# A change to a kernel

A Trainium2 kernel in raw Bass. Each change is traced through the code before it is run; then its result is given, and at the end why.

## The inputs

From the reference program:

~~~python
D_MODEL = 1024
BATCH = 1
SEQ = 256
DEPTH = 1
DEC_BATCH = 1
DEC_SEQ = 1024
PAST_LEN = 512
GRID_W = 64
D_A = D_MODEL
A_GROUPS = 4
A_CHUNK = 128
D_B = D_MODEL
POOL_WINDOWS = (2, 4, 8, 16)
B_GROUPS = len(POOL_WINDOWS)
B_GW = D_B // B_GROUPS
RET_HEADS = 4
RET_DV = D_MODEL // RET_HEADS
RET_DK = RET_DV // 2
RET_CHUNK = 128
PEER_HEADS = 8
PEER_NKEYS = 128
PEER_EXPERTS = PEER_NKEYS * PEER_NKEYS
PEER_DKEY = 256
PEER_TOPK = 16
PEER_BLOCK = 128
N_BRANCH = 3
EPS = 1e-6
IN_SPLITS = (D_A, D_A, D_B, RET_HEADS * RET_DK, RET_HEADS * RET_DK, RET_HEADS * RET_DV,
             RET_HEADS * RET_DV, RET_HEADS * RET_DV, N_BRANCH * D_MODEL)
IN_COLS = sum(IN_SPLITS)
IN_OFFSETS = tuple(int(o) for o in np.cumsum(IN_SPLITS)[:-1])
kernel_name = 'hybrid_gmlp_pool_retention_peer_flow_step'
_drawn_inputs = setup_inputs
def setup_inputs(seed: int = 0) -> dict:
    key = jax.random.key(seed)
    ks = jax.random.split(key, 21)
    f32 = jnp.float32
    nrm = lambda k, shape, s: jax.random.normal(k, shape, f32) * s
    base_logit = jnp.log(2.0 ** (5.0 + jnp.arange(RET_HEADS, dtype=f32)) - 1.0)
    return {
        'x_prompt': nrm(ks[0], (BATCH, SEQ, D_MODEL), 1.0),
        'x_sample': nrm(ks[1], (DEC_BATCH, DEC_SEQ, D_MODEL), 1.0),
        'state_ret': nrm(ks[2], (DEC_BATCH, DEPTH, 2, RET_HEADS, RET_DK, RET_DV), 1.0),
        'c': nrm(ks[3], (DEC_BATCH, D_MODEL), 1.0),
        'c_ctx': nrm(ks[4], (D_MODEL,), 1.0),
        'w_mod': nrm(ks[5], (DEPTH, D_MODEL, 6 * D_MODEL), 0.5 * D_MODEL ** -0.5),
        'b_mod': nrm(ks[6], (DEPTH, 6 * D_MODEL), 0.01),
        'norm_g': 1.0 + nrm(ks[7], (DEPTH, 2, D_MODEL), 0.02),
        'w_in': nrm(ks[8], (DEPTH, D_MODEL, IN_COLS), D_MODEL ** -0.5),
        'w_out': nrm(ks[9], (DEPTH, D_MODEL, D_MODEL), D_MODEL ** -0.5),
        'gmlp_ws': nrm(ks[10], (DEPTH, A_GROUPS, A_CHUNK, A_CHUNK), 0.5 * A_CHUNK ** -0.5),
        'gmlp_b': 1.0 + nrm(ks[11], (DEPTH, A_GROUPS, A_CHUNK), 0.02),
        'gmlp_ln_g': 1.0 + nrm(ks[12], (DEPTH, D_A), 0.02),
        'pool_w': nrm(ks[13], (DEPTH, B_GROUPS, B_GW, B_GW), B_GW ** -0.5),
        'pool_scale': 1.0 + nrm(ks[14], (DEPTH, D_B), 0.02),
        'ret_decay': base_logit[None, None, :] + nrm(ks[15], (DEPTH, 2, RET_HEADS), 0.1),
        'peer_wq': nrm(ks[16], (DEPTH, D_MODEL, PEER_HEADS * PEER_DKEY), D_MODEL ** -0.5),
        'peer_subkeys': nrm(ks[17], (DEPTH, PEER_HEADS, 2, PEER_NKEYS, PEER_DKEY // 2), (PEER_DKEY // 2) ** -0.5),
        'peer_u': nrm(ks[18], (DEPTH, PEER_EXPERTS, D_MODEL), D_MODEL ** -0.5),
        'peer_v': nrm(ks[19], (DEPTH, PEER_EXPERTS, D_MODEL), 0.5),
        'final_norm_g': 1.0 + nrm(ks[20], (D_MODEL,), 0.02),
    }
def setup_inputs(seed=0):
    import zlib
    import numpy as np
    out = dict(_drawn_inputs(seed))
    spreads = {}
    factors = {'gmlp_b': 200.0,
     'gmlp_ln_g': 200.0,
     'pool_scale': 140.678,
     'final_norm_g': 26.975,
     'state_ret': 23.272,
     'peer_wq': 5.366,
     'peer_subkeys': 5.408,
     'peer_u': 6.06,
     'peer_v': 5.387}
    for name, (base, spread) in spreads.items():
        noise = np.random.default_rng([zlib.crc32(name.encode()), seed]).standard_normal(out[name].shape)
        drawn = base * np.exp(spread * noise) if base else spread * noise
        out[name] = __import__('jax').numpy.asarray(drawn.astype(out[name].dtype))
    for name, factor in factors.items():
        out[name] = (out[name] * factor).astype(out[name].dtype)
    return out
~~~

## The kernel

This version passes the check below. Parts that the changes do not touch are left out, as marked.

~~~python
from contextlib import ExitStack
from dataclasses import dataclass
import numpy as np
import concourse.bass as bass
from concourse import mybir
ALU = mybir.AluOpType
ACT = mybir.ActivationFunctionType
AX = mybir.AxisListType
F32 = mybir.dt.float32
U32 = mybir.dt.uint32
P = 128
D = 1024
KD = D // P
CTX = 256
LAT = 1024
T = CTX + LAT
NC = T // P
CC = CTX // P
# ... lines 19 to 22 left out
GW = D // G
HEADS = 4
DK = 128
DV = 256
PH = 8
NK = 128
TOP = 16
UW = 512
# ... lines 31 to 36 stand in the diff
LHS = 8
KEEP = 6
ROWS = P
NR = NC * ROWS
ACT_LAG, PE_LAG = 1, 3
# ... lines 42 to 51 stand in the diff
    return ((at[:, None] >= at[None, :] - a) & (at[:, None] <= at[None, :] + b)).astype(np.float64)
def pool_constants():
# ... lines 54 to 68 left out
    first, last = half * rows // 2 - a, (half + 1) * rows // 2 - 1 + b
# ... lines 70 to 77 left out
    pair, g, qq = rr // 32, rr // 16 % 2, rr % 16
# ... lines 79 to 87 left out
class Event:
# ... lines 89 to 102 left out
    y: int = -1
    e: int = -1
# ... lines 105 to 116 stand in the diff
    def add(self, kind, n=0, unit=None, unit_tiles=None, pe=0.0, act=0.0, dve=0.0, **kw):
        ev = Event(kind, n=n, t=self.tiles if n else -1, cost=(pe, act, dve), **kw)
        if unit is not None:
            if not self.units or self.units[-1] != unit:
                self.units.append(unit)
                ev.first = True
            ev.u = len(self.units) - 1
            self.last[ev.u] = self.tiles + (unit_tiles or n) - 1
        self.tiles += n
        self.front.append(ev)
        return ev
    def norm(self, ev):
        ev.q, self.norms = self.norms, self.norms + 1
    def square(self, ev):
        ev.s, self.squares = self.squares, self.squares + 1
    def gate(self, ev):
        ev.x, self.gates = self.gates, self.gates + 1
    def silu(self, ev):
        ev.y, self.silus = self.silus, self.silus + 1
    def takes(self, ev, what):
        ev.e = len(self.ins)
        self.ins.append(what)
    def hs(self, p):
        ev = self.add("hs", i=p, act=2.6, dve=2.6)
        self.norm(ev)
        self.square(ev)
    def ht(self, p):
# ... lines 144 to 149 stand in the diff
        segs = max(1, nch // 4)
        for h in range(HEADS):
# ... lines 152 to 163 stand in the diff
                self.at["kt", G_, h, it] = ev.t
                self.at["sc", G_, h, it] = ev.t + 1
            def second(it):
                ev = self.add("sB", 2, g=G_, h=h, i=it, z=self.states, pe=2.8, act=1.4, dve=1.0)
                self.states += 1
                self.at["o", G_, h, it] = ev.t
# ... lines 170 to 184 stand in the diff
            for i in range(nch):
                ev = self.add("z", 1, ("wz", j, G_), g=G_, i=i, j=j, pe=7.0, act=.6)
                self.at["z", G_, j, i] = ev.t
            if G_ and j:
                self.add("gin", g=0)
            todo = [(g, half) for g in (2 * j, 2 * j + 1) for half in range(2 if G_ else 1)]
            for n, (g, half) in enumerate(todo):
                unit = ("mlat", g, half) if G_ else ("mctx",)
                for b in range(2 if G_ else 1):
# ... lines 194 to 196 left out
                    if n and b == 0:
# ... lines 198 to 203 stand in the diff
        self.pools += n
        self.at["pw", G_, step] = ev.t + n - 1
    def group(self, k):
        cs = GROUPS[k]
# ... lines 208 to 213 left out
        ev = self.add("ln1", g=k, dve=.5)
# ... lines 215 to 264 left out
        def h2c(i):
# ... lines 266 to 268 left out
        for i in range(n + 2):
            if i < n:
                h2a(i)
            if 1 <= i <= n:
# ... lines 273 to 317 stand in the diff
        for e, n in enumerate(takes):
            k = self.front[n].g
# ... lines 320 to 323 left out
    def merge(self):
# ... lines 325 to 327 left out
        for k, cs in enumerate(GROUPS):
# ... lines 329 to 335 left out
        self.loaded, self.tail, self.x_at, self.gt_at, row = set(), [], 0, 0, 0
        for n, ev in enumerate(self.front):
            self.events.append(ev)
            self.spare(row, n + 1)
# ... lines 340 to 348 stand in the diff
            self.events.append(ev)
# ... lines 350 to 377 left out
        self.eng, self.sem, self.n = eng, sem, 0
    def step(self, ins):
        self.n += 1
        return ins.then_inc(self.sem, 1)
# ... lines 382 to 384 left out
    def link(self, ins):
        self.step(ins)
        self.settle()
def build(nc, a):
    plan = Plan()
    units, last, at, ins = plan.units, plan.last, plan.at, plan.ins
    with ExitStack() as ctx:
        def sb(name, shape, dt=F32):
            return ctx.enter_context(nc.sbuf_tensor(name, shape, dt))
        def sem(name):
            return ctx.enter_context(nc.semaphore(name))
        slots = sb("slots", [P, SLOTS, 2 * D])
        ring = sb("ring", [P, 2, KD * UW])
        arena = sb("arena", [P, 14848])
        def view(at0, n, text=None, **kw):
            v = arena[:, at0:at0 + n]
            return v.rearrange(text, **kw) if text else v
        def unit(u):
            return ring[:, u % 2, :].rearrange("p (k n) -> p k n", k=KD)
        width = [len(cs) * P for cs in STAGES]
# ... lines 405 to 412 stand in the diff
        zb = [view(0, 4 * w, "p (c d) -> p c d", d=UW) for w in width]
        S = view(12 * D, D, "p (r b d) -> p r b d", r=2, b=2)
        m8h = view(13 * D, UW)
        pw = view(13 * D + UW, D, "p (g b n) -> p g b n", g=2, b=2)
        A = view(0, 3 * D, "p (c d) -> p c d", c=3)
# ... lines 418 to 424 left out
        qp = view(10 * D, 2 * UW, "p (b n) -> p b n", b=2)
        qpT = view(11 * D, 2 * UW, "p (b n) -> p b n", b=2)
# ... lines 427 to 433 stand in the diff
        qd = tmp[:, 2, :].rearrange("p (b r n) -> p b r n", b=2, r=2)
# ... lines 435 to 439 left out
        fold = sb("fold", [P, HALF])
# ... lines 441 to 448 left out
        dots = sb("dots", [P, LHS])
# ... lines 450 to 456 stand in the diff
        s1 = sb("s1", [P, KD, 2])
        pk = sb("pk", [P, 2, 4, KD])
# ... lines 459 to 475 left out
        tv = sb("tv", [P, 2, TOP])
        ti = sb("ti", [P, 2, TOP], U32)
        tf = sb("tf", [P, 2, TOP])
        rest = sb("rest", [P, NK])
# ... lines 480 to 493 left out
        def bank(t):
            return ps[:, 2 + t % BANKS, :]
        hTd = nc.dram_tensor("hT_scratch", [NC, P, KD, P], F32, kind="Internal").ap()
# ... lines 497 to 500 left out
        m8d = nc.dram_tensor("mask_scratch", [HEADS, P, UW], F32, kind="Internal").ap()
        modd = nc.dram_tensor("mod_scratch", [8, D], F32, kind="Internal").ap()
# ... lines 503 to 509 stand in the diff
        full = [sem(f"full_{b}") for b in range(BANKS)]
        freed = [sem(f"freed_{b}") for b in range(BANKS)]
        unit_in = [sem(f"unit_in_{b}") for b in range(2)]
        x_in = [sem(f"x_in_{b}") for b in range(5)]
        x1_out = [sem(f"x1_out_{c}") for c in range(NC)]
        h2_out = [sem(f"h2_out_{c}") for c in range(NC)]
        o_out = [sem(f"o_out_{b}") for b in range(INS)]
        pool_out = [sem(f"pool_out_{b}") for b in range(2)]
        in_in = [sem(f"in_in_{b}") for b in range(INS)]
        h2R_in = [sem(f"h2R_in_{b}") for b in range(2)]
        row_in = [sem(f"row_in_{b}") for b in range(SLOTS)]
        acc_free = [s["acc0_free"], s["acc1_free"]]
        def filled(eng, t):
            eng.wait_ge(full[t % BANKS], t // BANKS + 1)
        def emptied(eng, t):
            eng.wait_ge(freed[t % BANKS], t // BANKS + 1)
# ... lines 526 to 529 left out
        def before(G_, ctx_count, lat_count):
# ... lines 531 to 536 stand in the diff
        def _(sp):
            def load_unit(u):
# ... lines 539 to 541 left out
                dst, done = ring[:, u % 2, :], unit_in[u % 2]
                if what == "late":
                    for b in range(2):
                        sp.dma_start(dst[:, b * 2 * D:(b + 1) * 2 * D], a["wlate"][2 * n + b]).then_inc(done, 16)
# ... lines 546 to 553 left out
                else:
                    src = {"wmod": ("wmod", n), "head": ("whead", 2 * n), "head2": ("whead", 2 * n + 1),
                           "wz": ("wz", n), "wa": ("wa", n), "wgb": ("wgb", n), "wout": ("wout", n)}
                    name, row = src[what] if what != "mlat" else ("mlat", 2 * n + units[u][2])
                    sp.dma_start(dst, a[name][row]).then_inc(done, 16)
            def load_x(p):
# ... lines 560 to 595 stand in the diff
                    for r in range(2):
# ... lines 597 to 603 left out
                elif k == "z" and ev.i == 0:
                    if ev.j == 0:
# ... lines 606 to 612 stand in the diff
                    sp.dma_start(pw.rearrange("p g b n -> p (g b n)"), a["poolw"][:, ev.j * D:(ev.j + 1) * D]
                                 ).then_inc(s["pw_in"], 16)
                elif k == "pw":
                    for n in range(ev.n):
                        b = (ev.y + n) % 2
                        emptied(sp, ev.t + n)
                        for c2 in range(2):
                            c = c2 if ev.g == 0 else CC + 4 * ev.j + 2 * n + c2
                            sp.dma_start(yd[c][:, ev.i * GW:(ev.i + 1) * GW], inb[:, b, c2 * GW:(c2 + 1) * GW]
                                         ).then_inc(pool_out[b], 16)
# ... lines 623 to 630 stand in the diff
                            sp.wait_ge(x1_out[c], 16)
                        sp.wait_ge(s["h2_done"], BASE[g])
                    for i, c in enumerate(cs):
                        sp.dma_start(hTg(g)[:, :, i * P:(i + 1) * P], hTd[c]).then_inc(s["hg_in"], 16)
                elif k == "gln":
# ... lines 636 to 642 stand in the diff
                            sp.wait_ge(h2_out[c], 16)
                        filled(sp, at["h2c", GROUPS[g - 1][-1]])
# ... lines 645 to 647 left out
                elif k == "ln1":
                    g = ev.g
                    if g < 2:
# ... lines 651 to 657 stand in the diff
                elif k == "gmod":
                    sp.wait_ge(s["modd_out"], 16)
                    filled(sp, at["tr", ev.g])
                    for v in range(3):
                        row = 4 * of_latents(GROUPS[ev.g][0]) + v
                        sp.dma_start(gmod[:, v, :], modd[row:row + 1, :].to_broadcast([P, D])
                                     ).then_inc(s["gm_in"], 16)
# ... lines 665 to 682 left out
            sp.wait_ge(s["y_out"], 16 * NC)
        @block.gpsimd
        def _(pool):
            st = Steps(pool, s["pool_step"])
# ... lines 687 to 692 stand in the diff
            st.step(g.iota(relb, [[-1, P]], base=0, channel_multiplier=1,
# ... lines 694 to 705 left out
            st.step(g.affine_select(out=ident[:, :], in_=ident[:, :], compare_op=ALU.not_equal, fill=1.0,
                                    base=0, pattern=[[-1, P]], channel_multiplier=1))
            st.link(g.affine_select(out=fold[:, :], in_=fold[:, :], compare_op=ALU.not_equal, fill=1.0,
# ... lines 709 to 714 stand in the diff
            pool.sem_inc(s["pool_consts"], 1)
            pool.wait_ge(s["exps_done"], 1)
            for h in range(HEADS):
                st.step(g.affine_select(out=m8[:, h, 0:P], in_=m8[:, h, 0:P], compare_op=ALU.is_ge,
                                        fill=0.0, base=0, pattern=[[1, P]], channel_multiplier=-1))
                st.step(g.affine_select(out=m8[:, h, P:2 * P], in_=m8[:, h, P:2 * P], compare_op=ALU.is_ge,
                                        fill=0.0, base=0, pattern=[[-1, P]], channel_multiplier=1))
            st.settle()
            pool.sem_inc(s["mask_done"], 1)
            for R in range(NR):
# ... lines 725 to 738 stand in the diff
            A_ = nc.scalar.activation
            for dst, name in ((cond[:, :], "cond"), (bmod[:, :], "bmod"), (ng[:, :], "ng"),
                              (decay[:, :], "decay"), (bsp[:, :], "bsp"), (mix[:, :], "mix"),
# ... lines 742 to 748 stand in the diff
            A_(lg[:, 3, :], lg[:, 2, :], ACT.Ln).then_inc(s["lg_ln"], 1)
            eng.wait_ge(s["lg_done"], 1)
            eng.wait_ge(s["pool_consts"], 1)
# ... lines 752 to 782 left out
            for ev in plan.events:
# ... lines 784 to 818 left out
                elif k == "hs":
# ... lines 820 to 823 left out
                    A_(junk, xin[ev.i][:, 1, :], ACT.Square, accum_out=sqs[:, ev.s % 4, 1:2]
                       ).then_inc(s["sq_done"], 1)
# ... lines 826 to 832 stand in the diff
                    for b in range(2):
                        kk = 2 * ev.j + b
# ... lines 835 to 843 stand in the diff
                    if ev.h:
                        eng.wait_ge(s["sm_done"], scans_by(ev.g, ev.h))
                    dst = (qT if k == "hq" else kT)[ev.g]
                    A_(dst[:, ev.j * w:(ev.j + 1) * w], bank(t)[:, 0:w], ACT.Copy,
                       scale=1.0 if k == "hq" else float(DK ** -0.5)).then_inc(freed[t % BANKS], 1)
                elif k == "hv":
                    filled(eng, t)
                    A_(vv[ev.g][:, 2 * ev.j:2 * ev.j + 2, :], bank(t).rearrange("p (c d) -> p c d", c=2),
                       ACT.Copy).then_inc(freed[t % BANKS], 1)
# ... lines 853 to 932 left out
                elif k == "h2c":
                    for b in range(2):
                        filled(eng, t + b)
                        A_(h2T[:, ev.i, 4 * b:4 * b + 4, :], bank(t + b).rearrange("p (k n) -> p k n", k=4),
                           ACT.Copy).then_inc(freed[(t + b) % BANKS], 1)
                elif k == "wq":
                    m, pairs = ev.i, 4 * len(GROUPS[ev.g])
                    if m < pairs:
                        filled(eng, t)
                        A_(qp[:, m % 2, :], bank(t), ACT.Copy).then_inc(freed[t % BANKS], 1)
                    if 1 <= m <= pairs:
# ... lines 944 to 949 stand in the diff
                    exps(ev.z)
        @block.tensor
        def _(pe):
            mm, transpose = nc.tensor.matmul, nc.tensor.transpose
            def room(t):
                if t >= BANKS:
                    pe.wait_ge(freed[t % BANKS], t // BANKS)
            def group(out, pairs):
                for n, (lhsT, rhs) in enumerate(pairs):
                    done = mm(out, lhsT, rhs, start=n == 0, stop=n == len(pairs) - 1)
                return done
            def row(R):
                p, g2, _, _, _ = row_of(R)
                n = R % ROWS
                start, stop = n == 16 * g2, n == 96 + 16 * g2 + 15
                pe.wait_ge(s["w_done"], R + 1)
                if start and p:
# ... lines 967 to 973 stand in the diff
            for ev in plan.events:
                k, t = ev.kind, ev.t
# ... lines 976 to 979 left out
                if ev.first:
                    pe.wait_ge(unit_in[ev.u % 2], unit_count(ev.u))
# ... lines 982 to 998 stand in the diff
                    pe.wait_ge(s["pk_done"], 1)
                    transpose(bank(t)[0:HALF, 0:P], pk.rearrange("p j v b -> p (j v b)"),
                              ident[:, :]).then_inc(full[t % BANKS], 1)
                elif k == "ht":
                    room(t)
                    pe.wait_ge(s["x_done"], 5)
                    for n in range(4):
                        kk, c = 2 * ev.j + n // 2, n % 2
                        done = transpose(bank(t)[:, n * P:(n + 1) * P],
                                         xin[ev.i][:, c, kk * P:(kk + 1) * P], ident[:, :])
                    done.then_inc(full[t % BANKS], 1)
# ... lines 1010 to 1019 stand in the diff
                elif k == "hv":
                    room(t)
# ... lines 1022 to 1026 left out
                    done.then_inc(full[t % BANKS], 1)
# ... lines 1028 to 1086 left out
                elif k == "pw":
# ... lines 1088 to 1090 left out
                    for n in range(ev.n):
                        room(t + n)
                        for c2 in range(2):
                            pairs = []
                            for b in range(2):
# ... lines 1096 to 1099 left out
                                pairs.append((src, pw[:, ev.i % 2, b, :]))
                            done = group(bank(t + n)[:, c2 * GW:(c2 + 1) * GW], pairs)
# ... lines 1102 to 1109 stand in the diff
                    room(t)
                    w2 = ring[:, ev.u % 2, :].rearrange("p (m k n) -> p m k n", m=2, k=KD)
# ... lines 1112 to 1115 left out
                    done.then_inc(full[t % BANKS], 1)
# ... lines 1117 to 1181 left out
        def _(dve):
# ... lines 1183 to 1200 left out
            def mod_columns(t, first_block):
                filled(dve, t)
                v.tensor_tensor(mod[:, first_block:first_block + 4, :],
                                bank(t)[:, 0:8].rearrange("p (b j) -> p b j", b=4),
                                bmod[:, first_block:first_block + 4].unsqueeze(2).to_broadcast([P, 4, 2]),
                                ALU.add).then_inc(freed[t % BANKS], 1)
# ... lines 1207 to 1210 left out
            def inverse_roots(q, n):
                dve.wait_ge(s["std_done"], q + 1)
                st.link(v.reciprocal(rsts[:, q % 4, 0:n], stds[:, q % 4, 0:n]))
# ... lines 1214 to 1223 stand in the diff
            def top16(values, spare, out_v, out_i):
                st.link(v.max(out_v[:, 0:8], values))
                st.step(v.max_index(out_i[:, 0:8], out_v[:, 0:8], values))
                st.link(v.match_replace(spare, out_v[:, 0:8], values, LOWEST))
# ... lines 1228 to 1238 stand in the diff
                st.step(v.tensor_copy(tf[:, :, :], ti[:, :, :]))
# ... lines 1240 to 1243 left out
                v.tensor_scalar(nmax[:, b, hd:hd + 1], best[:, 0:1], -1.0, None, ALU.mult
                                ).then_inc(s["top_done"], 1)
            def experts(ev):
# ... lines 1247 to 1259 left out
                for g2 in range(2):
                    for i in range(2):
                        here = picked[g2 * HALF:(g2 + 1) * HALF, :, :].rearrange("p v (q i) -> p v i q", i=2)
                        done = v.scalar_tensor_tensor(
# ... lines 1264 to 1281 left out
            for ev in plan.events:
# ... lines 1283 to 1312 left out
                elif k == "hs":
# ... lines 1314 to 1316 left out
                    for c in range(2):
# ... lines 1318 to 1333 stand in the diff
                        st.step(v.tensor_scalar(pk[:, j, 0, :], mod[:, 16:24, j], 0.5, None, ALU.mult))
# ... lines 1335 to 1431 left out
                elif k == "mix":
                    dve.wait_ge(s["tmp_free"], at["ga", ev.g, 1, ev.i] + 1)
                    for j in range(2):
                        filled(dve, t + j)
                        for b in range(2):
                            g2 = 2 * j + b
                            dst = A[:, ev.i, g2 * GW:(g2 + 1) * GW]
                            done = v.scalar_tensor_tensor(out=dst, in0=bank(t + j)[:, b * GW:(b + 1) * GW],
# ... lines 1440 to 1445 left out
                elif k == "rg":
# ... lines 1447 to 1452 left out
                    for r in range(2):
                        part = slice(r * DV, (r + 1) * DV)
                        done = v.scalar_tensor_tensor(out=o[:, part], in0=o[:, part],
# ... lines 1456 to 1502 left out
                    v.tensor_tensor(h, h, gmod[:, 2, :], ALU.add).then_inc(s["h2_done"], 1)
# ... lines 1504 to 1536 left out
        at = gm0 + 2 * D + h * DV
# ... lines 1538 to 1584 left out
~~~

## The check

Each version is built for the chip and then run in the instruction-level simulator with its race detector on. The run must end, and the outputs must be finite and agree with the reference within bounds. A version can fail by a data race, a semaphore race, a deadlock, NaN or inf, wrong values, a read of memory that it has not written, or a refusal by the build. The simulator fills memory that was never written with NaN and refuses most reads of bytes that still belong to an earlier tile. The race detector takes semaphore waits and drains, with what follows from them, as order. Queue order serves between TensorE's matmuls and transposes, except in the row-tile case below; on another engine it does not order a compute instruction's write after an earlier compute instruction's read, whatever the distance. It also counts as data races, when nothing orders them, two engines on one PSUM bank and 32-partition quadrant, reads included; two matmuls from different row tiles of one tiling mode into one bank and quadrant; and two Pool instructions in which different Q7 cores both read or both write the same 16 partitions, the cores being counted from each operand's start partition. A wait on an engine's compute instruction covers its earlier compute instructions. Most reads of SBUF or PSUM bytes last written under another tensor's name are refused, padding included.

## Change 1, to the kernel above

~~~diff
--- before.py
+++ after.py
@@ -31,6 +31,7 @@
 LOWEST = -3.0e38
 HALF = P // 2
 SLOTS = 8
+FEW = 6
 BANKS = 6
 TMPS = 3
 INS = 4
@@ -42,10 +43,10 @@
 RANK_LAG = 3
 LAST_PACE = 2.9
 STAGES = ((0, 1), tuple(range(CC, NC)))
-GROUPS = ((2,), (0, 1), (3, 4, 5), (6, 7), (8, 9))
+GROUPS = ((0, 1), (2, 3), (4, 5, 6), (7, 8, 9))
 ORDER = tuple(c for cs in GROUPS for c in cs)
 BASE = tuple(sum(len(cs) for cs in GROUPS[:k]) for k in range(len(GROUPS) + 1))
-FIRST = (1, 0)
+FIRST = (0, 1)
 def box_matrix(n, w):
     a, b = w // 2, w - 1 - w // 2
     at = np.arange(n)
@@ -105,12 +106,13 @@
     z: int = -1
     cost: tuple = (0.0, 0.0, 0.0)
     loads: tuple = ()
+    ready: tuple = ()
 class Plan:
     def __init__(self):
         self.front, self.units, self.last, self.at, self.ins = [], [], {}, {}, []
         self.tiles = self.norms = self.squares = self.gates = self.silus = 0
         self.scans = self.states = self.pools = 0
-        self.ready, self.prepared = {}, {}
+        self.ready, self.prepared, self.filler = {}, {}, iter(())
         self.make_front()
         self.events = []
         self.merge()
@@ -144,6 +146,10 @@
         for n in range(4):
             ev = self.add("ht", 1, i=p, j=n, pe=1.6, act=0.8)
             self.at["ht", p, n] = ev.t
+    def late(self, n):
+        self.at["mod", 4 + n] = self.add("late", 1, ("late", n), j=n, pe=4.5, act=.6).t
+    def fold(self, n):
+        self.at["fold", n] = self.add("fold", 1, j=n, pe=1.2, dve=.2).t
     def stage(self, G_):
         cs = STAGES[G_]
         nch = len(cs)
@@ -152,12 +158,15 @@
             for seg in range(segs):
                 ev = self.add("hq", 1, ("head", h, G_), g=G_, h=h, j=seg, pe=7.0 * nch / 8, act=.6)
                 self.at["q", G_, h, seg] = ev.t
+                self.fill()
             for seg in range(segs):
                 ev = self.add("hk", 1, ("head", h, G_), g=G_, h=h, j=seg, pe=7.0 * nch / 8, act=.6)
                 self.at["k", G_, h, seg] = ev.t
+                self.fill()
             for i in range(nch // 2):
                 ev = self.add("hv", 1, ("head", h, G_), g=G_, h=h, j=i, pe=7.0, act=.6)
                 self.at["v", G_, h, i] = ev.t
+                self.fill()
             def first(it):
                 ev = self.add("sA", 2, g=G_, h=h, i=it, z=self.scans, pe=1.9, act=.6, dve=1.0)
                 self.scans += 1
@@ -170,15 +179,20 @@
                 self.at["kv", G_, h, it] = ev.t + 1
             first(0)
             if G_ == FIRST[0]:
-                self.add("late", 1, ("late", 2 * h), j=2 * h, pe=9.8, dve=.2)
+                self.late(2 * h)
             for it in range(1, nch):
                 first(it)
                 second(it - 1)
             if G_ == FIRST[0]:
-                self.add("late", 1, ("late", 2 * h + 1), j=2 * h + 1, pe=9.8, dve=.2)
+                self.late(2 * h + 1)
+                self.fold(4 + 2 * h)
             second(nch - 1)
+            if G_ == FIRST[0]:
+                self.fold(5 + 2 * h)
         if G_ == FIRST[0]:
             self.add("pack", 1, pe=.3, act=.4, dve=1.0)
+        for _ in self.filler:
+            pass
         self.norm(self.add("on", g=G_, act=.2, dve=.4))
         step = 0
         for j in range(2):
@@ -198,6 +212,9 @@
                         self.pool_weights(G_, step + n - 1, todo[n - 1])
             self.pool_weights(G_, step + len(todo) - 1, todo[-1])
             step += len(todo)
+    def fill(self):
+        for _ in range(2):
+            next(self.filler, None)
     def pool_weights(self, G_, step, what):
         n = 2 if G_ else 1
         ev = self.add("pw", n, g=G_, i=what[0], j=what[1], z=step, y=self.pools, pe=1.8 * n, dve=.7 * n)
@@ -273,45 +290,66 @@
                 h2b(i - 1)
             if i >= 2:
                 h2c(i - 2)
-        if k == 0:
-            self.add("cin", g=1)
-        elif k < len(GROUPS) - 1:
+        if 1 <= k < len(GROUPS) - 1:
             self.add("gin", g=k + 1)
             self.add("gln", g=k + 1)
-        pairs = 4 * n
-        for m in range(pairs + RANK_LAG):
-            tiles = (m < pairs) + (1 <= m <= pairs) + (2 <= m <= pairs + 1)
-            if tiles:
-                ev = self.add("wq", tiles, ("wq", m // n, k) if m < pairs else None, unit_tiles=1, g=k, i=m,
-                              pe=7.0 * (m < pairs) + 1.6 * (1 <= m <= pairs) + 1.0 * (m >= 2), act=1.2)
-            if 2 <= m <= pairs + 1:
-                self.at["rank", k, m - 2] = ev.t + tiles - 1
-            if m >= RANK_LAG:
-                at = m - RANK_LAG
-                for hd in range(2):
-                    pair, i = divmod(at, n)
-                    for part in "abc":
-                        self.add("top" + part, g=k, i=at, h=2 * pair + hd, j=hd, c=cs[i], p=BASE[k] + i,
-                                 z=4 * BASE[k] + at, y=self.at["rank", k, at],
-                                 act=.8 * (hd == 0 and part == "c"), dve=3.3)
-                    if hd == 0 and at:
-                        pair, i = divmod(at - 1, n)
-                        self.ready[BASE[k] + i, pair] = len(self.front)
-        self.add("gsm", g=k, z=4 * BASE[k] + pairs - 1, act=.8, dve=2.0)
-        self.ready[BASE[k] + n - 1, 3] = len(self.front)
+    def query(self, k, m):
+        n, pairs = len(GROUPS[k]), 4 * len(GROUPS[k])
+        tiles = (m < pairs) + (1 <= m <= pairs) + (2 <= m <= pairs + 1)
+        ev = self.add("wq", tiles, ("wq", m // n, k) if m < pairs else None, unit_tiles=1, g=k, i=m,
+                      pe=7.0 * (m < pairs) + 1.6 * (1 <= m <= pairs) + 1.0 * (m >= 2), act=1.2)
+        if 2 <= m:
+            self.at["rank", k, m - 2] = ev.t + tiles - 1
+    def queries(self, k):
+        for m in range(4 * len(GROUPS[k]) + 2):
+            self.query(k, m)
+    def ranking(self, k):
+        cs = GROUPS[k]
+        n, pairs = len(cs), 4 * len(cs)
+        for m in range(RANK_LAG if k else 0):
+            self.query(k, m)
+            yield
+        for m in range(pairs):
+            if k and m + RANK_LAG < pairs + 2:
+                self.query(k, m + RANK_LAG)
+                yield
+            pair, i = divmod(m, n)
+            for hd in range(2):
+                for part in "abc":
+                    ev = self.add("top" + part, g=k, i=m, h=2 * pair + hd, j=hd, c=cs[i], p=BASE[k] + i,
+                                  z=4 * BASE[k] + m, y=self.at["rank", k, m],
+                                  act=.8 * (hd == 0 and part == "c"), dve=3.3)
+                    if part == "c" and hd == 0 and m:
+                        before, ib = divmod(m - 1, n)
+                        ev.ready = (BASE[k] + ib, before)
+                    yield
+        ev = self.add("gsm", g=k, z=4 * BASE[k] + pairs - 1, act=.8, dve=2.0)
+        ev.ready = (BASE[k] + n - 1, 3)
+        yield
     def make_front(self):
-        for p in (1, 2, 3, 4, 0):
+        for p in (0, 1, 2, 3, 4):
             self.hs(p)
             if p < 4:
-                u = p - 1 if p else 3
-                self.add("mod", 1, ("wmod", u), j=u, pe=9.8, dve=.2)
-        for p in (1, 2, 3, 4, 0):
+                ev = self.add("mod", 1, ("wmod", p), j=p, pe=4.5, act=.6)
+                self.at["mod", p] = ev.t
+                if p:
+                    self.fold(p - 1)
+        self.fold(3)
+        for p in (0, 1, 2, 3, 4):
             self.ht(p)
+        self.stage(0)
+        self.group(0)
+        self.queries(0)
+        self.add("lin")
+        self.filler = self.ranking(0)
         self.stage(1)
-        self.group(0)
-        self.stage(0)
         for k in range(1, len(GROUPS)):
             self.group(k)
+            for _ in self.ranking(k):
+                pass
+        for n, ev in enumerate(self.front):
+            if ev.ready:
+                self.ready[ev.ready] = n + 1
         takes = [n for n, ev in enumerate(self.front) if ev.e >= 0]
         start = {k: next(n for n, ev in enumerate(self.front) if ev.kind == "ln1" and ev.g == k)
                  for k in range(len(GROUPS))}
@@ -340,9 +378,20 @@
             while row + 1 <= due[n + 1] and self.ready[row_of(row)[0], row_of(row)[2]] <= n + 1:
                 self.row(row, n + 1)
                 row += 1
+            if ev.kind == "gsm" and ev.g == 0:
+                self.few = -(-(row + 1) // FEW) * FEW
         while row < NR + PE_LAG:
             self.row(row, len(self.front))
             row += 1
+    def slot(self, R):
+        return R % FEW if R < self.few else (FEW + R - self.few) % SLOTS
+    def use(self, R):
+        if R < self.few:
+            return R // FEW + 1
+        n = FEW + R - self.few
+        return n // SLOTS + (self.few // FEW if n % SLOTS < FEW else 1)
+    def displaced(self, R):
+        return R - FEW if R < self.few else R - SLOTS if R >= self.few + SLOTS - FEW else -1
     def row(self, R, n):
         self.events.append(Event("row", i=R))
         for ev in self.tail[:1]:
@@ -405,8 +454,10 @@
         xin = [slots[:, p, :].rearrange("p (c d) -> p c d", c=2) for p in range(NC // 2)]
         m8 = slots[:, 5, :].rearrange("p (h v) -> p h v", h=HEADS)
         grid = slots[:, 6, 0:UW].rearrange("p (v n) -> p v n", v=4)
-        early = slots[:, 7, :].rearrange("p (k t) -> p k t", k=KD)
-        hT = [view(4 * D, KD * w, "p (k t) -> p k t", k=KD) for w in width]
+        modrow = slots[:, 6, UW:3 * UW].rearrange("p (b n) -> p b n", b=2)
+        scond = slots[:, 6, 3 * UW:3 * UW + KD * 32].rearrange("p (k j) -> p k j", k=KD)
+        score = slots[:, 6:8, :].rearrange("p s (m n) -> p (s m) n", n=UW)
+        hT = [slots[:, 7, :].rearrange("p (k t) -> p k t", k=KD), view(4 * D, KD * LAT, "p (k t) -> p k t", k=KD)]
         qT = [view(0, w) for w in width]
         kT = [view(w, w) for w in width]
         vv = [view(2 * w, 2 * w, "p (c d) -> p c d", d=DV) for w in width]
@@ -427,7 +478,7 @@
         subk = view(12 * D, 2 * D)
         def hTg(k):
             n = len(GROUPS[k])
-            return view(4 * D, KD * n * P, "p (k t) -> p k t", k=KD)
+            return view(4 * D, KD * n * P, "p (k t) -> p k t", k=KD) if k else hT[0]
         tmp = sb("tmp", [P, TMPS, UW])
         kd = tmp[:, 0, :].rearrange("p (b r n) -> p b r n", b=2, r=2)
         sm = tmp[:, 1, :].rearrange("p (b n) -> p b n", b=2)
@@ -450,7 +501,7 @@
         gelus = sb("gelus", [P, LHS])
         wgts = sb("wgts", [P, LHS])
         cond = sb("cond", [P, KD * 2])
-        scond = sb("scond", [P, KD, 2])
+        sel = sb("sel", [P, 2])
         bmod = sb("bmod", [P, 48])
         ng = sb("ng", [P, 2 * KD])
         mod = sb("mod", [P, 48, 2])
@@ -503,7 +554,7 @@
         names = """const_in silu_done pool_consts decay_in lg_exp lg_u lg_ln lg_done exps_done mask_done
             m8_out m8_in mod_done pk_done modd_out lng_in subk_in psc_in pw_in hT_out hg_in state_in state_out
             sm_done state_done zero_done zv_done sq_done ms_done std_done x_done tmp_free gate_done in_free
-            h2_done gm_in top_done exp_done gsm_done idx_done dot_done w_done row_free
+            h2_done gm_in hl_in cond_done top_done exp_done gsm_done idx_done dot_done w_done row_free
             acc0_free acc1_free gt2_in yx_in y_sum y_sq y_ms y_std y_done y_out
             act_step dve_step pool_step""".split()
         s = {n: sem(n) for n in names}
@@ -531,6 +582,8 @@
             return 0 if G_ == FIRST[0] else (ctx_count, lat_count)[FIRST[0]]
         def scans_by(G_, h=HEADS):
             return before(G_, HEADS * CC, HEADS * (NC - CC)) + len(STAGES[G_]) * h
+        def slot(R):
+            return slots[:, plan.slot(R), :]
         last_rank = at["rank", 0, 4 * len(GROUPS[0]) - 1]
         block = ctx.enter_context(nc.Block())
         @block.sync
@@ -560,36 +613,36 @@
                 for c in range(2):
                     sp.dma_start(xin[p][:, c, :], a["x"][2 * p + c]).then_inc(x_in[p], 16)
             load_unit(0)
-            load_x(1)
+            load_x(0)
             load_unit(1)
-            for p in (2, 3, 4, 0):
+            for p in range(1, NC // 2):
                 load_x(p)
             for ev in plan.events:
                 if ev.first and 1 <= ev.u < len(units) - 1:
                     load_unit(ev.u + 1)
                 k = ev.kind
-                if k == "ht" and ev.j == 3:
+                if k == "ht" and ev.i and ev.j == 3:
                     emptied(sp, ev.t)
-                    for c in range(2):
-                        from_, n = (hT[1], 2 * ev.i - CC + c) if ev.i else (early, c)
-                        sp.dma_start(hTd[2 * ev.i + c], from_[:, :, n * P:(n + 1) * P]).then_inc(s["hT_out"], 16)
-                elif k == "cin":
-                    sp.wait_ge(s["hT_out"], 16 * NC)
+                    for c in range(2 * ev.i, 2 * ev.i + 2):
+                        sp.dma_start(hTd[c], hT[1][:, :, (c - CC) * P:(c - CC + 1) * P]).then_inc(s["hT_out"], 16)
+                elif k == "lin":
+                    sp.wait_ge(s["hT_out"], 16 * (NC - CC))
                     for c in GROUPS[0]:
                         sp.wait_ge(x1_out[c], 16)
-                    sp.wait_ge(s["h2_done"], BASE[1])
-                    for c in range(CC):
-                        sp.dma_start(hT[0][:, :, c * P:(c + 1) * P], hTd[c]).then_inc(s["hg_in"], 16)
+                        filled(sp, at["h2c", c])
+                    filled(sp, last_rank)
+                    for c in range(CC, NC):
+                        sp.dma_start(hT[1][:, :, (c - CC) * P:(c - CC + 1) * P], hTd[c]).then_inc(s["hl_in"], 16)
                 elif k == "hq" and ev.j == 0:
                     if ev.h:
                         sp.wait_ge(s["state_done"], scans_by(ev.g, ev.h))
                         filled(sp, at["kv", ev.g, ev.h - 1, len(STAGES[ev.g]) - 1])
                     if ev.g:
+                        if ev.h == 0:
+                            filled(sp, last_rank)
+                            sp.wait_ge(s["m8_out"], 16)
                         for r in range(2):
                             sp.dma_start(S[:, r, 0, :], a["state"][r, ev.h]).then_inc(s["state_in"], 16)
-                    else:
-                        filled(sp, last_rank)
-                        sp.wait_ge(s["m8_out"], 16)
                         sp.dma_start(m8h, m8d[ev.h]).then_inc(s["m8_in"], 16)
                 elif k == "sB":
                     emptied(sp, ev.t)
@@ -606,7 +659,7 @@
                         for b in (2, 3):
                             sp.wait_ge(o_out[b], 32 * scans_by(ev.g) // INS)
                         sp.dma_start(psc, a["psc"]).then_inc(s["psc_in"], 16)
-                        if ev.g == 0:
+                        if ev.g:
                             filled(sp, last_rank)
                     else:
                         filled(sp, at["pw", ev.g, 3 if ev.g else 1])
@@ -623,8 +676,7 @@
                 elif k == "gin":
                     g = ev.g
                     cs = GROUPS[g]
-                    sp.wait_ge(s["hT_out"], 16 * NC)
-                    if g == 0:
+                    if g == 1:
                         filled(sp, at["z", 1, 1, 7])
                     else:
                         for c in GROUPS[g - 1]:
@@ -636,7 +688,7 @@
                     g = ev.g
                     if g < 2:
                         filled(sp, at["pw", FIRST[g], 7 if FIRST[g] else 3])
-                    if g == 1:
+                    if g == 0:
                         sp.wait_ge(s["state_out"], 16 * 2 * HEADS)
                     if g:
                         for c in GROUPS[g - 1]:
@@ -651,7 +703,7 @@
                         G_ = FIRST[g]
                         emptied(sp, at["pw", G_, 7 if G_ else 3])
                         for b in range(2):
-                            sp.wait_ge(pool_out[b], 32 * (8 + 2 * g))
+                            sp.wait_ge(pool_out[b], 32 * (2 + 8 * g))
                         for b in range(INS):
                             sp.wait_ge(o_out[b], 32 * scans_by(G_) // INS)
                     sp.wait_ge(s["sq_done"], 5 + BASE[g])
@@ -687,6 +739,8 @@
             g = nc.gpsimd
             st.step(g.memset(ident[:, :], 0.0))
             st.step(g.memset(fold[:, :], 0.0))
+            st.step(g.memset(sel[:, :], 0.0))
+            st.step(g.memset(scond, 0.0))
             relf, relb, rowf, rowb = (grid[:, v, :] for v in range(4))
             st.step(g.iota(relf, [[1, P]], base=0, channel_multiplier=-1,
                            allow_small_or_imprecise_dtypes=True))
@@ -709,6 +763,9 @@
                                     base=0, pattern=[[-1, HALF]], channel_multiplier=1))
             st.step(g.affine_select(out=fold[:, :], in_=fold[:, :], compare_op=ALU.not_equal, fill=1.0,
                                     base=-HALF, pattern=[[-1, HALF]], channel_multiplier=1))
+            for b in range(4):
+                st.link(g.affine_select(out=sel[:, :], in_=sel[:, :], compare_op=ALU.not_equal, fill=1.0,
+                                        base=-32 * b, pattern=[[-1, 2]], channel_multiplier=1))
             st.step(g.tensor_scalar(relf, relf, 0.0, None, ALU.max))
             st.step(g.tensor_scalar(relb, relb, 0.0, None, ALU.max))
             st.settle()
@@ -725,14 +782,16 @@
                 p, g2, pair, col, head = row_of(R)
                 if R == 0:
                     pool.wait_ge(s["m8_out"], 16)
-                    pool.wait_ge(s["hT_out"], 16 * NC)
+                    pool.wait_ge(s["hT_out"], 16 * (NC - CC))
+                if R == plan.few:
+                    pool.wait_ge(s["idx_done"], 8 * BASE[1])
                 pool.wait_ge(s["idx_done"], 2 * pair_number(p, pair) + head % 2 + 1)
-                if R >= SLOTS:
-                    pool.wait_ge(s["row_free"], R - SLOTS + 1)
+                if plan.displaced(R) >= 0:
+                    pool.wait_ge(s["row_free"], plan.displaced(R) + 1)
                 g.indirect_dma_start(
-                    out=slots[:, R % SLOTS, :], out_offset=None, in_=a["peer"],
+                    out=slot(R), out_offset=None, in_=a["peer"],
                     in_offset=bass.IndirectOffsetOnAxis(ap=idxR[:, p % KEEP, g2, col:col + 1], axis=0),
-                ).then_inc(row_in[R % SLOTS], 16)
+                ).then_inc(row_in[plan.slot(R)], 16)
         @block.scalar
         def _(eng):
             st = Steps(eng, s["act_step"])
@@ -742,7 +801,8 @@
                               (fg[:, :], "fg")):
                 eng.dma_start(dst, a[name]).then_inc(s["const_in"], 16)
             eng.wait_ge(s["const_in"], 16 * 7)
-            A_(scond.rearrange("p k j -> p (k j)"), cond[:, :], ACT.Silu).then_inc(s["silu_done"], 1)
+            eng.wait_ge(s["pool_consts"], 1)
+            A_(scond[:, :, 0:2], cond.rearrange("p (k j) -> p k j", k=KD), ACT.Silu).then_inc(s["silu_done"], 1)
             eng.wait_ge(s["decay_in"], 1)
             A_(lg[:, 1, :], lg[:, 0, :], ACT.Exp, scale=-1.0).then_inc(s["lg_exp"], 1)
             eng.wait_ge(s["lg_u"], 1)
@@ -826,7 +886,7 @@
                     root(ev.q, 2)
                 elif k == "ht":
                     G_ = int(ev.i > 0)
-                    dst = hT[1][:, :, (ev.i - 1) * 2 * P:ev.i * 2 * P] if ev.i else early
+                    dst = hT[1][:, :, (ev.i - 1) * 2 * P:ev.i * 2 * P] if ev.i else hT[0]
                     filled(eng, t)
                     if ev.j == 0:
                         eng.wait_ge(s["mod_done"], 1)
@@ -835,9 +895,19 @@
                         e = A_(dst[:, kk, :], bank(t)[:, b * 2 * P:(b + 1) * 2 * P],
                                ACT.Identity, scale=s1[:, kk, G_:G_ + 1], bias=mod[:, kk, G_:G_ + 1])
                     e.then_inc(freed[t % BANKS], 1)
+                elif k in ("mod", "late"):
+                    n = ev.j + 4 * (k == "late")
+                    filled(eng, t)
+                    if n >= 2:
+                        filled(eng, at["fold", n - 2])
+                    A_(modrow[:, n % 2, :], bank(t), ACT.Copy).then_inc(freed[t % BANKS], 1)
                 elif k in ("hq", "hk"):
                     w = min(UW, width[ev.g])
                     filled(eng, t)
+                    if k == "hq" and ev.h == 0 and ev.j == 0 and ev.g == 1:
+                        eng.wait_ge(s["h2_done"], BASE[1])
+                        for c in GROUPS[0]:
+                            eng.wait_ge(h2_out[c], 16)
                     if k == "hq" and ev.h == 0 and ev.j == 0 and ev.g == FIRST[0]:
                         eng.wait_ge(s["mask_done"], 1)
                         eng.dma_start(m8d.rearrange("h p v -> p h v"), m8).then_inc(s["m8_out"], 16)
@@ -944,6 +1014,10 @@
                         t1 = t + (m < pairs)
                         filled(eng, t1)
                         A_(qpT[:, (m - 1) % 2, :], bank(t1), ACT.Copy).then_inc(freed[t1 % BANKS], 1)
+                    if ev.g == 0 and m >= 2:
+                        t2 = at["rank", 0, m - 2]
+                        filled(eng, t2)
+                        A_(score[:, m - 2, :], bank(t2), ACT.Copy).then_inc(freed[t2 % BANKS], 1)
                 elif k == "topc" and ev.j == 0 and ev.i:
                     exps(ev.z - 1)
                 elif k == "gsm":
@@ -967,7 +1041,7 @@
                     pe.wait_ge(acc_free[g2], p)
                 for j in range(2):
                     done = mm(ps[j * HALF:(j + 1) * HALF, g2, :], lhs[:, R % LHS, :],
-                              slots[:, R % SLOTS, D + j * UW:D + (j + 1) * UW], start=start, stop=stop)
+                              slot(R)[:, D + j * UW:D + (j + 1) * UW], start=start, stop=stop)
                 done.then_inc(s["row_free"], 1)
             pe.wait_ge(s["silu_done"], 1)
             pe.wait_ge(s["pool_consts"], 1)
@@ -982,17 +1056,26 @@
                 w = unit(ev.u)
                 if k == "mod":
                     room(t)
-                    for b in range(4):
-                        done = group(bank(t)[:, 2 * b:2 * b + 2],
-                                     [(w[:, kk, b * P:(b + 1) * P], scond[:, kk, :]) for kk in range(KD)])
+                    for kk in (0, 2, 4, 6, 1, 3, 5, 7):
+                        b = kk // 2
+                        done = mm(bank(t)[32 * b:32 * b + 32, :], scond[:, kk, :], w[:, kk, :],
+                                  start=kk % 2 == 0, stop=kk % 2 == 1)
                     done.then_inc(full[t % BANKS], 1)
                 elif k == "late":
                     room(t)
                     w2 = ring[:, ev.u % 2, :].rearrange("p (m k n) -> p m k n", m=2, k=KD)
+                    for m in range(2):
+                        for kk in (0, 2, 4, 6, 1, 3, 5, 7):
+                            b = kk // 2
+                            done = mm(bank(t)[32 * b:32 * b + 32, m * DV:(m + 1) * DV], scond[:, kk, :], w2[:, m, kk, :],
+                                      start=kk % 2 == 0, stop=kk % 2 == 1)
+                    done.then_inc(full[t % BANKS], 1)
+                elif k == "fold":
+                    room(t)
+                    emptied(pe, at["mod", ev.j])
                     for b in range(4):
-                        done = group(bank(t)[:, 2 * b:2 * b + 2],
-                                     [(w2[:, b // 2, kk, b % 2 * P:(b % 2 + 1) * P], scond[:, kk, :])
-                                      for kk in range(KD)])
+                        done = mm(bank(t)[:, 2 * b:2 * b + 2], modrow[:, ev.j % 2, b * P:(b + 1) * P], sel[:, :],
+                                  start=True, stop=True)
                     done.then_inc(full[t % BANKS], 1)
                 elif k == "pack":
                     room(t)
@@ -1010,10 +1093,10 @@
                 elif k in ("hq", "hk"):
                     room(t)
                     n = min(UW, width[ev.g])
-                    for p in ((2 * ev.j + 1, 2 * ev.j + 2) if ev.g else ()):
-                        emptied(pe, at["ht", p, 3])
-                    if ev.g == 0:
-                        pe.wait_ge(s["hg_in"], 16 * BASE[2])
+                    if ev.g:
+                        pe.wait_ge(s["hl_in"], 16 * (NC - CC))
+                    else:
+                        emptied(pe, at["ht", 0, 3])
                     c0 = P * (k == "hk")
                     group(bank(t)[:, 0:n], [(w[:, kk, c0:c0 + P], hT[ev.g][:, kk, ev.j * n:(ev.j + 1) * n])
                                             for kk in range(KD)]).then_inc(full[t % BANKS], 1)
@@ -1102,8 +1185,8 @@
                         done.then_inc(full[(t + n) % BANKS], 1)
                 elif k in ("v", "u", "ga", "rg", "gb"):
                     room(t)
-                    if k == "v" and ev.first and ev.j == 0:
-                        pe.wait_ge(s["hg_in"], 16 * BASE[ev.g + 1])
+                    if k == "v" and ev.first and ev.j == 0 and ev.g:
+                        pe.wait_ge(s["hg_in"], 16 * (BASE[ev.g + 1] - CC))
                     group(bank(t), [(hTg(ev.g)[:, kk, ev.i * P:(ev.i + 1) * P], w[:, kk, :])
                                     for kk in range(KD)]).then_inc(full[t % BANKS], 1)
                 elif k == "gc":
@@ -1214,10 +1297,10 @@
             def row(R):
                 p, g2, _, _, _ = row_of(R)
                 dve.wait_ge(h2R_in[g2], 32 * (p + 1))
-                dve.wait_ge(row_in[R % SLOTS], 16 * (R // SLOTS + 1))
+                dve.wait_ge(row_in[plan.slot(R)], 16 * plan.use(R))
                 if R >= LHS:
                     dve.wait_ge(s["w_done"], R - LHS + 1)
-                u = slots[:, R % SLOTS, 0:D]
+                u = slot(R)[:, 0:D]
                 v.tensor_tensor_reduce(out=u, in0=u, in1=h2R[:, g2, :], scale=1.0, scalar=0.0,
                                        op0=ALU.mult, op1=ALU.add,
                                        accum_out=dots[:, R % LHS:R % LHS + 1]).then_inc(s["dot_done"], 1)
@@ -1228,11 +1311,15 @@
                 st.link(v.max(out_v[:, 8:16], spare))
                 st.link(v.max_index(out_i[:, 8:16], out_v[:, 8:16], spare))
             def rank_sides(ev):
-                filled(dve, ev.y)
+                if ev.g:
+                    filled(dve, ev.y)
+                else:
+                    emptied(dve, ev.y)
+                found = bank(ev.y) if ev.g else score[:, ev.i, :]
                 for side in range(2):
                     f = 2 * ev.j + side
-                    top16(bank(ev.y)[:, f * NK:(f + 1) * NK], rest[:, :], tv[:, side, :], ti[:, side, :])
-                if ev.j:
+                    top16(found[:, f * NK:(f + 1) * NK], rest[:, :], tv[:, side, :], ti[:, side, :])
+                if ev.g and ev.j:
                     dve.sem_inc(freed[ev.y % BANKS], 1)
             def rank_sums(ev):
                 b, hd = ev.z % 2, ev.j
@@ -1318,16 +1405,14 @@
                         here = xin[ev.i][:, c, :]
                         done = v.tensor_scalar(here, here, rsts[:, ev.q % 4, c:c + 1], None, ALU.mult)
                     done.then_inc(s["x_done"], 1)
-                elif k == "mod":
+                elif k == "fold":
                     mod_columns(t, 4 * ev.j)
                     if ev.j == 3:
                         emptied(dve, t)
                         v.scalar_tensor_tensor(out=s1[:, :, :], in0=mod[:, 8:16, :], scalar=1.0,
                                                in1=ng[:, 0:8].unsqueeze(2).to_broadcast([P, KD, 2]),
                                                op0=ALU.add, op1=ALU.mult).then_inc(s["mod_done"], 1)
-                elif k == "late":
-                    mod_columns(t, 16 + 4 * ev.j)
-                    if ev.j == 7:
+                    if ev.j == 11:
                         emptied(dve, t)
                 elif k == "pack":
                     for j in range(2):
~~~

### Trace

1. Hunks in order.
   - Constants: `FEW = 6`, `GROUPS = ((0, 1), (2, 3), (4, 5, 6), (7, 8, 9))`, `FIRST = (0, 1)`, so `BASE = (0, 2, 4, 7, 10)`.
   - Plan: `ready` field, `late`/`fold`/`fill`, ranking as a generator. The tail of `group` drops `cin` and adds `gin` and `gln` for k+1 only when `1 <= k < len(GROUPS) - 1`. `make_front` now runs stage 0, group 0, `lin`, stage 1, then groups 1 to 3.
   - Gather slots: `slot`, `use`, `displaced`.
   - Buffers: `modrow` and `scond` in slot 6, `score` over slots 6 and 7, `hT[0]` in slot 7, `hTg(0)` = `hT[0]`; new `sel`.
   - Semaphores `hl_in` and `cond_done`.
   - SP: `ht` stores, `lin`, `hq`, `z`, `gin`, `gln`, `ln1` waits.
   - Pool: memsets, `sel` selects, row waits.
   - ACT: silu, `ht`, `mod`/`late` copies, `hq` waits, `score` copies.
   - PE: `mod`, `late`, `fold`, `hq`/`hk` waits, the `v` wait.
   - DVE: rows, `rank_sides`, `fold`.

2. The new modulation matmuls. Is the order legal? `for kk in (0, 2, 4, 6, 1, 3, 5, 7)` gives b = 0,1,2,3,0,1,2,3. `bank(t)[32 * b:32 * b + 32, :]` opens each quadrant at even kk and closes it at odd kk. The Trainium skill's page "PSUM — Partial Sum Buffer" makes a zero region one bank by the quadrants written, so the four groups do not clear one another. All have K=128, so no two row tiles meet. For `late`, m=0 closes all its groups before m=1 restarts the bits. The m=0 data stays, since only bits are cleared. Width 512 fp32 fills one bank. This closes.

3. Does `fold` sum the four quadrants? `sel` gets 1 where p − 32b − j = 0, so sel[32b+j, j] = 1 for j = 0, 1. The product `modrow[:, b-block].T @ sel` sums rows j, 32+j, 64+j and 96+j. The other rows of `modrow` come from zero columns of `scond`: `g.memset(scond, 0.0)` clears all 256 columns, and Silu fills columns 0:2 only after `eng.wait_ge(s["pool_consts"], 1)`. Pool settles before that increment. Nothing unwritten is read.

4. Does `modrow` get overwritten too soon? Slot n % 2 is rewritten after `filled(eng, at["fold", n - 2])`, and `fold` waits `emptied(pe, at["mod", ev.j])`. In stage 0, head h emits late 2h (n = 4+2h), late 2h+1 (n = 5+2h), then folds 4+2h and 5+2h. Late 2h needs fold 2+2h, which the previous head emitted; for h=0 that is fold 2, emitted in the prologue. This closes. In slot 6, `modrow` is columns 512:1536 and `scond` 1536:1792, disjoint and within 2048.

5. `score`. `score[:, m - 2, :]` for m = 2..9 uses indices 0..7, and (s m) gives 2·4 = 8 blocks, so it fits. It overwrites `hT[0]`, whose last group 0 reads precede rank matmuls in the PE queue. ACT waits `filled(eng, t2)` on those rank matmuls, and TensorE matmuls complete in order. This closes.

6. Slot arithmetic. `few` is a multiple of 6. R = few gives slot 6, R = few+1 gives 7, R = few+2 gives slot 0 with n = 8, so `use` = 1 + few/6, the next use. `displaced(few+2)` = few−6, the last early row in slot 0. Slots 6 and 7 start at use 1. `R == plan.few` waits `idx_done` for 16 increments, meaning all group 0 rankings. These counts agree.

7. `ht` stores. SP now stores only for ev.i = 1..4, 8 chunks, so `hT_out` reaches 128 = 16·(NC−CC). `hTd[0]` and `hTd[1]` are no longer written by any printed line. Question: does anything still load them?

8. The `gin` events. In `stage`, outside every hunk, the text remains `if G_ and j:` / `self.add("gin", g=0)`. The hunks there cover old lines 170 to 184 and then resume at 198, so the `gin` line between them is unchanged. In `stage(1)` at j = 1, event `gin` with g = 0 is emitted. `group(k)` emits `gin` for k+1 at k = 1 and k = 2, hence g = 2 and 3. The printed plan emits `gin` with g = 1 nowhere, although the handler was changed to `if g == 1:` / `filled(sp, at["z", 1, 1, 7])`.

9. SP at `gin` with g = 0. The test `g == 1` is false, so the else branch runs `for c in GROUPS[g - 1]`. `GROUPS[-1]` is `(7, 8, 9)`. SP waits `x1_out[7]`, `x1_out[8]` and `x1_out[9]` at 16, then `h2_done` at `BASE[0]` = 0. Those x1 stores belong to group 3, planned after stage 1 and groups 1 and 2.

10. Can group 3 get there without SP? Ring units come only from SP: `if ev.first and 1 <= ev.u < len(units) - 1: load_unit(ev.u + 1)`, at most one unit ahead. Later units such as the `mlat` ones after the next, and every unit of groups 1 to 3, are behind SP's wait. PE waits `unit_in[ev.u % 2]` for each. So PE stops in stage 1, group 3 never runs, and `x1_out[7]` never moves: a cycle between SP and PE.

11. Independently, `v` of group 1 waits `hg_in` at 16·(BASE[2]−CC) = 32. With no `gin` for g = 1, its producers before that point are only the g = 0 loads behind the blocked wait. Had SP got past, it would have loaded the never-written `hTd[0]`, a read fault that is not reached.

12. Remaining place: `gin` lost `sp.wait_ge(s["hT_out"], 16 * NC)`. Group 0 writes `qp` at arena 10D while the latent stores read 4D..12D. Whether ACT is ordered after those stores depends partly on left-out lines, so a race there stays possible but undecided. `lin` itself waits `hT_out` at 128, `h2c` and `last_rank` before refilling `hT[1]`.

13. Weighing. The stale `gin` event with g = 0 blocks SP on every schedule, through `GROUPS[-1]`, and SP is the sole loader of the weights that group 3 needs. This is certain, most of it from printed lines. The possible arena race ranks lower. The forecast is a run that stops in stage 1 with SP and PE waiting on each other.

Verdict before the run: it deadlocks (chance of passing: 3 in 100).

### Result

The version deadlocked.

~~~text
DeadlockException: Deadlock detected!
simulate(): machine quiescent with 5 timeline(s) still parked — deadlock:
  Core 0: SP waits for an instruction of its own.
  Core 0: SP is stuck at I-460 (EventSemaphore, just before kernel.py:686): x1_out_7 (Sem184) is 0 and must be >= 16. SP I-816 (DMACopy, kernel.py:719) would add 16, but comes 196 instructions after this wait, on the same engine.
  Core 0: PE is stuck at I-22692 (EventSemaphore, just after kernel.py:1043): unit_in_1 (Sem171) is 480 and must be >= 496. SP I-465 (DMACopy, kernel.py:611) would add 16, but comes 4 instructions after I-460, where SP is stuck; 34 more instructions would add to it.
  Core 0: PL is stuck at I-1718 (RegisterMove, just before kernel.py:791): row_free (Sem144) is 158 and must be >= 159. PE I-22705 (Matmult, kernel.py:1043) would add 1, but comes 12 instructions after I-22692, where PE is stuck; 1121 more instructions would add to it.
  Core 0: DVE is stuck at I-31230 (EventSemaphore, just before kernel.py:1489): full_4 (Sem162) is 60 and must be >= 61. PE I-22716 (Matmult, kernel.py:1033) would add 1, but comes 20 instructions after I-22692, where PE is stuck; 47 more instructions would add to it.
  Core 0: ACT is stuck at I-9522 (EventSemaphore, just before kernel.py:968): full_3 (Sem161) is 60 and must be >= 61. PE I-22702 (Matmult, kernel.py:1033) would add 1, but comes 10 instructions after I-22692, where PE is stuck; 47 more instructions would add to it.
~~~

## Trying a fix

Steps 8 to 10 found it. `x1_out_7` at 0 is SP's wait from `GROUPS[-1]`; PE's `unit_in_1`, 480 of 496, needs a load four instructions behind it. The event must name group 1, the number the handler now tests and the `v` wait counts.

~~~diff
--- before.py
+++ after.py
@@ -201,5 +201,5 @@
                 self.at["z", G_, j, i] = ev.t
             if G_ and j:
-                self.add("gin", g=0)
+                self.add("gin", g=1)
             todo = [(g, half) for g in (2 * j, 2 * j + 1) for half in range(2 if G_ else 1)]
             for n, (g, half) in enumerate(todo):
~~~

With g = 1, SP waits only for the last `z`, then loads chunks 2 and 3 over columns that PE has finished reading. `lin` has already waited for their stores. Counts agree: `hg_in` reaches 32, 80 and 128 for groups 1 to 3, as `v` asks. The risk is a fault in groups 1 to 3, which the stopped run never reached, or in the later gather slots; left-out lines bear on both. Passing is more likely than not. Chance of passing: 72 in 100.

The patched version passed the check.

The patched version passed, on the simulator and not on a chip. The run bears out the cause and the counts of the forecast, and no fault showed in groups 1 to 3 or in the later gather slots. The patch cures the fault: the `gin` of stage 1 now takes the branch that the change wrote for it. It adds no wait beyond that and gives up no part of the change.

## Why change 1 failed

The rule is Python's: a negative index counts from the end, so `GROUPS[g - 1]` at g = 0 names the last group without any error. It turns into a deadlock because SP runs its instructions in order and the awaited store stands later in its own stream. Before the change the handler tested `if g == 0:`, which matched the literal in `self.add("gin", g=0)` and kept g = 0 out of the else branch.

A chip would hang as well: the in-order SP stream waits for an increment placed later in that stream.

The trace in hindsight. Steps 8 to 10 decided it and hold: the unchanged `gin` with g = 0, `GROUPS[-1]`, and SP as sole loader of the units. Step 8 inferred the unchanged line from the text between hunks, soundly. Steps 10 and 13 draw the cycle through PE, but the message shows a shorter one in SP alone: the store that would raise `x1_out_7` is SP's own I-816, 196 instructions after the wait. PE's stop on `unit_in_1` follows from SP's stop and is not needed for the deadlock.

Step 12 left a race undecided where `gin` lost its `hT_out` wait. The lost wait has no part in that question: in the new plan this `gin` comes after group 0 and after `lin`, which waits `hT_out` at 128, so a wait there could not have ordered group 0's writes of `qp`, and its old count of 160 would never be reached. The patched version passes without it. A likely reason why group 0's writes do not race, resting partly on left-out lines, is that SP's later loads run on the same rings as the latent stores, and within one ring a later packet's write comes after an earlier packet's read. An engine that waits for a load spread over all the rings that the stores used is ordered after their reads of the arena.

Step 11's consequence, a read of unwritten `hTd[0]`, was never run; in the patched version g = 1 loads chunks 2 and 3.

To carry over. When a change renumbers groups and edits a handler's `g == ...` test, check every place that emits the event with a literal index, and evaluate `GROUPS[g - 1]` at g = 0, where Python wraps to the last group.
